# A change to a kernel

A Trainium2 kernel in Tile for eight cores. Each change is traced through the code before it is run; then its result is given, and at the end why.

## The inputs

From the reference program:

~~~python
D_MODEL = 1024
BATCH = 1
SEQ = 256
DEPTH = 2
N_HEADS = 8
KV_HEADS = 2
GROUP = N_HEADS // KV_HEADS
HEAD_DIM = 64
Q_DIM = N_HEADS * HEAD_DIM
KV_DIM = KV_HEADS * HEAD_DIM
WINDOW = 128
BLOCK = 128
NUM_BUCKETS = 32
MAX_DISTANCE = 128
CONV_DIM = 512
CONV_WIDTH = 31
N_BRANCHES = 2
GATE_DIM = N_BRANCHES * D_MODEL
IN_DIM = Q_DIM + 2 * KV_DIM + 2 * CONV_DIM + GATE_DIM
D_FF = 2816
PLE_DIM = 256
NEG_INF = -1e9
kernel_name = "hybrid_gated_swa_conformer_encoder"
_drawn_inputs = setup_float32
def setup_float32(seed: int = 0) -> dict:
    key = jax.random.key(0)
    ks = jax.random.split(key, 26)
    f32 = jnp.float32
    def w(k, shape, fan_in):
        return jax.random.normal(k, shape, f32) * (fan_in ** -0.5)
    def gain(k, shape):
        return 1.0 + 0.02 * jax.random.normal(k, shape, f32)
    L, D = DEPTH, D_MODEL
    return {
        "x": jax.random.normal(ks[0], (BATCH, SEQ, D), f32),
        "p": jax.random.normal(ks[1], (DEPTH, BATCH, SEQ, PLE_DIM), f32),
        "rel_bias": 0.1 * jax.random.normal(ks[2], (NUM_BUCKETS, N_HEADS), f32),
        "norm_ffn1": gain(ks[3], (L, D)),
        "w_ffn1_in": w(ks[4], (L, D, 2 * D_FF), D),
        "w_ffn1_out": w(ks[5], (L, D_FF, D), D_FF),
        "norm_mix": gain(ks[6], (L, D)),
        "w_in": w(ks[7], (L, D, IN_DIM), D),
        "q_norm": gain(ks[8], (L, HEAD_DIM)),
        "k_norm": gain(ks[9], (L, HEAD_DIM)),
        "sink": 0.5 * jax.random.normal(ks[10], (L, N_HEADS), f32),
        "conv_w": w(ks[11], (L, CONV_WIDTH, CONV_DIM), CONV_WIDTH),
        "conv_b": 0.02 * jax.random.normal(ks[12], (L, CONV_DIM), f32),
        "conv_ln_g": gain(ks[13], (L, CONV_DIM)),
        "conv_ln_b": 0.02 * jax.random.normal(ks[14], (L, CONV_DIM), f32),
        "w_attn_out": w(ks[15], (L, Q_DIM, D), Q_DIM),
        "w_conv_out": w(ks[16], (L, CONV_DIM, D), CONV_DIM),
        "w_o": w(ks[17], (L, D, D), D),
        "norm_ffn2": gain(ks[18], (L, D)),
        "w_ffn2_in": w(ks[19], (L, D, 2 * D_FF), D),
        "w_ffn2_out": w(ks[20], (L, D_FF, D), D_FF),
        "norm_pe": gain(ks[21], (L, D)),
        "w_pe_gate": w(ks[22], (L, D, D), D),
        "w_pe_proj": w(ks[23], (L, PLE_DIM, D), PLE_DIM),
    }
def setup_float32(seed=0):
    import zlib
    import numpy as np
    out = dict(_drawn_inputs(seed))
    spreads = {}
    factors = {'rel_bias': 8.0,
     'norm_ffn1': 5.686,
     'norm_mix': 6.101,
     'q_norm': 8.0,
     'k_norm': 8.0,
     'sink': 8.0,
     'conv_b': 14.215,
     'conv_ln_g': 18.909,
     'conv_ln_b': 24.563,
     'norm_ffn2': 6.232,
     'norm_pe': 64.0}
    for name, (base, spread) in spreads.items():
        noise = np.random.default_rng([zlib.crc32(name.encode()), seed]).standard_normal(out[name].shape)
        drawn = base * np.exp(spread * noise) if base else spread * noise
        out[name] = __import__('jax').numpy.asarray(drawn.astype(out[name].dtype))
    for name, factor in factors.items():
        out[name] = (out[name] * factor).astype(out[name].dtype)
    return out
def setup_inputs():
    return {k: jnp.asarray(v).astype(jnp.bfloat16) for k, v in setup_float32(0).items()}
~~~

## The kernel

This version passes the check below. Parts that the changes do not touch are left out, as marked.

~~~python
import math
from concourse import bass, mybir
from concourse.masks import make_identity
F32 = mybir.dt.float32
BF = mybir.dt.bfloat16
H16 = mybir.dt.float16
ACTF = mybir.ActivationFunctionType
OP = mybir.AluOpType
AX = mybir.AxisListType
G = [list(range(8))]
AXES = ("core_a", "core_b", "hbm")
NEG = -1.0e9
L = 2
D = 1024
FF = 352
NH = 2
T = 256 // NH
C = T // 8
C2, K1, K0 = 0.37550057, -3.33447552, 4.99758791
MAGIC = 0x5F375A86
def input_shard_spec():
    return {
        "w_ffn1_out": (None, AXES, None),
        "w_ffn2_out": (None, AXES, None),
        "conv_w": (None, None, AXES),
        "conv_b": (None, AXES),
        "rel_bias": (None, AXES),
        "sink": (None, AXES),
    }
def bucket_ranges():
    large = [(8, 8, 11), (9, 12, 15), (10, 16, 22), (11, 23, 31), (12, 32, 45),
             (13, 46, 63), (14, 64, 90), (15, 91, 128)]
    res = []
    for n in range(8):
        res.append((n, -n, -n))
        if n:
            res.append((16 + n, n, n))
    for b, lo, hi in large:
        res.append((b, -hi, -lo))
        res.append((16 + b, lo, hi))
    return res
def kernel(tc, ins, outs):
    nc = tc.nc
    out = outs[0]
    with (
# ... lines 46 to 50 left out
        tc.tile_pool(name="dr", bufs=1, space=bass.MemoryType.DRAM) as dp,
        tc.manual_schedule(engines={mybir.EngineType.PE, mybir.EngineType.Activation, mybir.EngineType.DVE,
                                    mybir.EngineType.SP, mybir.EngineType.Pool}),
    ):
        def load(dst, src, eng=None):
            return (eng or nc.sync).dma_start(out=dst, in_=src)
        def big(name):
            return pp.tile([128, 512], F32, name=name, tag="big", bufs=3)
        def wide(name, dt=F32, w=512):
            return pp.tile([128, w], dt, name=name, tag="fo", bufs=2)
        def small(name, w=256):
            return pp.tile([128, 512], F32, name=name, tag="sm", bufs=2)[:, 0:w]
        def tpt(name, w, dt=H16):
            return pp.tile([128, w], dt, name=name, tag="tp", bufs=1)
        xt = cp.tile([128, 2, D], BF, name="xt")
        for j in range(2):
            load(xt[:, j, :], ins["x"][0, j * 128:(j + 1) * 128, :], nc.scalar)
        grow = cp.tile([80, 128], BF, name="grow")
# ... lines 69 to 71 left out
        def ld_g(i, eng):
            load(grow[goff[i]:goff[i + 1], :], gsrc[i], eng)
# ... lines 74 to 77 left out
        wz = cp.tile([128, 256], BF, name="wz")
        nc.vector.memset(wz[:], 0.0)
        def warm(n):
            t = pp.tile([128, 512], F32, name="warm", tag="tp", bufs=1)
            for i in range(n):
                nc.tensor.matmul(t[:, 0:256], wz[:, 0:128], wz[:], start=True, stop=True)
        warm(12)
        ident = cp.tile([128, 128], BF, name="ident")
        make_identity(nc, ident[:])
        flip = cp.tile([128, 128], BF, name="flip")
# ... lines 88 to 90 left out
        RX = []
        def bufs(nm, shape, dt=H16, n=NH):
            return [ap_.tile(shape, dt, name=f"{nm}{h}", tag=f"{nm}{h}") for h in range(n)]
# ... lines 94 to 100 left out
        fin = ap_.tile([64, 8, D], BF, name="fin")
# ... lines 102 to 108 left out
        def sem(t):
            return left.pop()
        W = {}
        PIECES = {}
        def w_cols(name, key, layer, pieces, width):
            t = wp.tile([128, 8, width], BF, name=f"{name}{layer}", tag=name, bufs=1)
# ... lines 115 to 126 left out
        def w_rows(name, key, layer, kt, nk=1):
            t = wp.tile([128, kt, D], BF, name=f"{name}{layer}", tag=name, bufs=1)
            src = ins[key][layer]
            full = src.shape[0] // 128
            lst = []
            for k in range(0, full, nk):
                n = min(nk, full - k)
                lst.append((t[:, k:k + n, :], src[k * 128:(k + n) * 128, :].rearrange("(k p) f -> p k f", p=128)))
            if full < kt:
                rem = src.shape[0] - full * 128
                lst.append((t[0:rem, full, :], src[full * 128:, :]))
            W[name, layer], PIECES[name, layer] = t, lst
        def declare(name, l):
            if name in ("f1i", "f2i"):
                w_cols(name, f"w_ffn{name[1]}_in", l, [(pid * FF, FF), (pid * FF + 2816, FF)], 2 * FF)
            elif name == "win":
                w_cols("win", "w_in", l, [(pid * 64, 64), (kv * 64 + 512, 64), (pid * 64 + 768, 64),
                                          (kv * 64 + 640, 64), (pid * 64 + 1280, 64), (pid * 256 + 1792, 256)], 576)
            else:
                key, kt = dict(f1o=("w_ffn1_out", 3), f2o=("w_ffn2_out", 3), wao=("w_attn_out", 4), wco=("w_conv_out", 4),
                               wo=("w_o", 8), wpp=("w_pe_proj", 2), wpg=("w_pe_gate", 8))[name]
                w_rows(name, key, l, kt)
        stream = [(name, l) for l in range(L) for name in ("f1i", "f1o", "win", "wao", "wco", "wo", "f2i", "wpp", "f2o", "wpg")]
        rest = []
        def fetch(n, gate=None):
            for i in range(n):
                if not rest:
                    declare(*stream[0])
                    rest.extend(PIECES[stream.pop(0)])
                d = load(*rest.pop(0))
                if i == 0 and gate is not None:
                    tc.add_manual_dep(
                        d.ins, gate.ins.name,
                        mybir.DependencyInfo(mybir.DependencyClass.Sync, mybir.DependencyReason.DATA),
                        reason="weights queue behind the exchange")
        fetch(8 + 3)
        xo = cp.tile([32, D], BF, name="xo")
        for h in range(NH):
            load(xo[h * C:(h + 1) * C, :], ins["x"][0, bass.ds(pid * C + h * T, C), :])
        rb = cp.tile([33, 1], BF, name="rb")
# ... lines 167 to 170 left out
        bidx = cp.tile([33, 512], BF, name="bidx")
# ... lines 172 to 174 left out
        prow = cp.tile([33, 1], F32, name="prow")
        nc.gpsimd.iota(prow[:], pattern=[[0, 1]], base=0, channel_multiplier=1, allow_small_or_imprecise_dtypes=True)
        hot = cp.tile([33, 512], BF, name="hot")
        nc.gpsimd.tensor_scalar(hot[:], bidx[:], prow[:, 0:1], None, OP.is_equal)
        crow = cp.tile([36, 128], BF, name="crow")
# ... lines 180 to 188 left out
        sinkb = cp.tile([128, L], BF, name="sinkb")
        load(sinkb[:], ins["sink"].rearrange("l o -> o l").to_broadcast([128, L]), nc.gpsimd)
        fetch(7)
        po = cp.tile([32, L, 256], BF, name="po")
# ... lines 193 to 195 left out
        def const(name, v, w=1, dt=F32):
            t = cp.tile([128, w], dt, name=name)
            nc.vector.memset(t[:], v)
            return t
# ... lines 200 to 206 left out
        ident_f = cp.tile([128, 128], F32, name="ident_f")
        nc.vector.tensor_copy(ident_f[:], ident[:])
        ident_q = cp.tile([128, 128], F32, name="ident_q")
        nc.vector.tensor_scalar_mul(ident_q[:], ident[:], 0.25)
        ident16 = cp.tile([128, 128], H16, name="ident16")
        nc.vector.tensor_copy(ident16[:], ident[:])
        i2 = cp.tile([128, 128], BF, name="i2")
# ... lines 214 to 216 left out
        xT = [ap_.tile([128, 8, 8, C], H16, name=f"xT_{h}") for h in range(NH)]
        tps, rs0 = [], []
        ss = cp.tile([128, 2], F32, name="ss")
        ones_f = const("ones_f", 1.0, 128)
        for h in range(NH):
# ... lines 222 to 225 left out
            if h == 0:
                gps0 = tpt("gps0", 96, BF)
                nc.tensor.transpose(gps0[:, 0:16], grow[0:16, :], ident[0:16, 0:16])
                g0 = cp.tile([128, 16], F32, name="g0")
                nc.vector.tensor_scalar_mul(g0[:], gps0[:, 0:16], C2 / 8.0)
            sq = tp.tile([128, D], BF, name="sq0", tag="snd", bufs=2)
            nc.scalar.activation(sq[:], xt[:, h, :], ACTF.Square, scale=1.0 / 32.0, accum_out=ss[:, h:h + 1])
        def x_gain(h):
            v = tps[h][:].rearrange("p (k r c) -> p k r c", k=8, c=C)
            for q in range(2):
                nc.vector.tensor_tensor(
                    xT[h][:, :, 4 * q:4 * q + 4, :].rearrange("p r k c -> p k r c"), v[:, 4 * q:4 * q + 4],
                    g0[:, 4 * q:4 * q + 4].unsqueeze(2).unsqueeze(3).to_broadcast([128, 4, 8, C]), OP.mult)
        toep = cp.tile([128, 384], BF, name="toep")
        def bias_strip(hot):
            sps = tpt("sps", 512, F32)
            nc.tensor.matmul(sps[0:1, :], rb[:], hot[:], start=True, stop=True)
            strip = cp.tile([1, 512], BF, name="strip")
            nc.scalar.copy(strip[:], sps[0:1, :])
            sdr = dp.tile([1, 512], BF, name="sdr")
            load(sdr[:], strip[:], nc.gpsimd)
            return lambda: load(toep[:], bass.AP(sdr[:].tensor, sdr[:].offset, [[1, 128], [1, 384]]), nc.gpsimd)
        def x_rows():
            x, r = (tp.tile([128, 2], F32, name=nm, bufs=1) for nm in ("msx", "rsx"))
            nc.vector.tensor_scalar_add(x[:], ss[:], 1e-6)
            for step in rsqrt_steps(r[:], x[:], 2, 1, "rx", 1):
                step()
            dg = []
            for h in range(NH):
                d = tp.tile([128, 128], F32, name=f"rdg{h}", bufs=1)
                nc.vector.tensor_scalar_mul(d[:], ident_f[:], r[:, h:h + 1])
                dg.append(d)
            return dg
        def x_scale(dg):
            ps = small("rsp")
            for h in range(NH):
                nc.tensor.matmul(ps[:, h * T:(h + 1) * T], ones_f[:], dg[h][:], start=True, stop=True)
            for h in range(NH):
                r = tp.tile([128, 8, C], F32, name=f"rs0_{h}", bufs=1)
                nc.scalar.copy(r[:].rearrange("p r c -> p (r c)"), ps[:, h * T:(h + 1) * T])
                rs0.append(r)
        I32 = mybir.dt.int32
        def rsqrt_steps(out_, x, n, shift, nm, b=2):
            y, m, a, t = (tp.tile([128, n], F32, name=f"{nm}_{i}", bufs=b) for i in "ymat")
            return [
                lambda: nc.vector.tensor_scalar(y[:].bitcast(I32), x.bitcast(I32), -0.5, float(MAGIC + (shift << 23)), OP.mult, OP.add),
                lambda: nc.vector.tensor_tensor(m[:], y[:], y[:], OP.mult),
                lambda: nc.vector.scalar_tensor_tensor(a[:], m[:], 0.25 ** shift, x, OP.mult, OP.mult),
                lambda: nc.vector.scalar_tensor_tensor(t[:], a[:], K1, a[:], OP.add, OP.mult),
                lambda: nc.vector.scalar_tensor_tensor(out_, t[:], K0, y[:], OP.add, OP.mult)]
        def rsqrt_to(out_, x, n, shift, nm, b=2, between={}):
            for i, step in enumerate(rsqrt_steps(out_, x, n, shift, nm, b)):
                if i in between:
                    between[i]()
                op = step()
            return op
        res = [None] * NH
        def xchg(cc, dst_tile, dst, src, sem, pat):
            kw = dict(repeat="R p f -> S p R f") if pat == "ag" else dict(rearrange="R p S f -> S p R f")
            inc = cc.remote_dma_broadcast_einops(dst, src, remote_sem=sem, **kw)
            cc.wait_inc(sem, inc, acquire=[dst_tile[:]])
        class Ffn:
            def __init__(self, l, which, h, u, rs):
                self.wi, self.wo = W[f"f{which}i", l], W[f"f{which}o", l]
                self.u, self.rs, self.ps, self.gu, self.b = u, rs, {}, {}, {}
                self.hid = tp.tile([128, 3, T], H16, name="hid")
            def mm(self, m, parts=(0, 1), ks=range(8), tile=None):
                rows = 128 if m < 2 else 96
                if m not in self.ps:
                    self.ps[m] = (tile or big)("gu")
                for s in parts:
                    for k in ks:
                        nc.tensor.matmul(self.ps[m][0:rows, s * T:(s + 1) * T],
                                         self.wi[:, k, s * FF + m * 128:s * FF + m * 128 + rows],
                                         self.u[:, :, k, :], start=(k == 0 and s == 0), stop=(k == 7 and s == 1))
            def scale(self, m):
                rows = 128 if m < 2 else 96
                gu = tp.tile([128, 2, T], H16, name="gu")
                nc.vector.tensor_tensor(
                    gu[0:rows].rearrange("p s (r c) -> p s r c", c=C),
                    self.ps[m][0:rows, 0:2 * T].rearrange("p (s r c) -> p s r c", s=2, c=C),
                    self.rs[0:rows].unsqueeze(1).to_broadcast([rows, 2, 8, C]), OP.mult)
                th = tp.tile([128, T], H16, name="th")
                nc.scalar.activation(th[0:rows], gu[0:rows, 0, :], ACTF.Tanh, scale=2.0)
                b = tp.tile([128, T], H16, name="fb")
                nc.vector.tensor_tensor(b[0:rows], gu[0:rows, 0, :], gu[0:rows, 1, :], OP.mult)
                self.gu[m], self.b[m] = th, b
            def hidden(self, m):
                rows = 128 if m < 2 else 96
                nc.vector.scalar_tensor_tensor(self.hid[0:rows, m, :], self.gu[m][0:rows], 1.0, self.b[m][0:rows],
                                               OP.add, OP.mult)
            def out(self, m, tile=None):
                rows = 128 if m < 2 else 96
                if m == 0:
                    self.po = [(tile or wide)("fo") for _ in range(2)]
                for d in range(8):
                    nc.tensor.matmul(self.po[d // 4][:, (d % 4) * T:(d % 4 + 1) * T],
                                     self.wo[0:rows, m, d * 128:(d + 1) * 128], self.hid[0:rows, m, :],
                                     start=(m == 0 and d % 4 == 0), stop=(m == 2 and d % 4 == 3))
            def send(self, cc, sem, recv):
                snd = tp.tile([128, 8, 8, C], H16, name="snd", tag="snd", bufs=2)
                for q in range(2):
                    dst = snd[:, :, 4 * q:4 * q + 4, :].rearrange("p s e c -> p e s c")
                    src = self.po[q][:].rearrange("p (e s c) -> p e s c", e=4, c=C)
                    if q == 0:
                        nc.vector.tensor_copy(dst, src)
                    else:
                        op = nc.scalar.copy(dst, src)
                xchg(cc, recv, recv[:], snd[:].rearrange("p s k c -> p s (k c)"), sem, "a2a")
                return op
        def new_res(h):
            return ap_.tile([128, 8, C], F32, name=f"res{h}", tag=f"res{h}", bufs=2)
        def keep_res(h, hp, scale):
            r = new_res(h)
            nc.vector.tensor_scalar_mul(r[:], hp, scale)
            res[h] = r
        def reduce_start(h):
            ps = small("red")
            nc.tensor.matmul(ps[:, 0:T], ident_q[:], res[h][:].rearrange("p k c -> p (k c)"), start=True, stop=False)
            return ps
        def reduce_mm(ps, recv):
            for s in range(8):
                nc.tensor.matmul(ps[:, 0:T], ident[:], recv[:, s, :], start=False, stop=(s == 7))
            return ps[:, 0:T].rearrange("p (k c) -> p k c", c=C)
        done = {}
        def scaled(hp, g):
            hg = tp.tile([128, 8, C], H16, name="hg")
            done["hg"] = nc.vector.tensor_tensor(hg[:], hp, g.unsqueeze(2).to_broadcast([128, 8, C]), OP.mult)
            return hg
        def send_u(cc, hg, u, sem):
            xchg(cc, u, u[:].rearrange("p r k c -> p r (k c)"), hg[:].rearrange("p k c -> p (k c)"), sem, "ag")
        def squares(hp, scale):
            sq = tp.tile([128, 8, C], BF, name="sq")
            nc.scalar.activation(sq[:], hp, ACTF.Square, scale=scale)
            return sq
        def stat_mm(sql):
            ps = small("ms")
            for i, sq in enumerate(sql):
                for k in range(8):
                    done["ms"] = nc.tensor.matmul(ps[:, i * C:(i + 1) * C], ones_d[:], sq[:, k, :], start=(k == 0), stop=(k == 7))
            return ps
        def stat_ms(ps):
            st = tp.tile([128, 1, C], F32, name="stm")
            return st, nc.vector.tensor_scalar_add(st[:, 0, :], ps[:, 0:C], 1e-6)
        def stat(ps, n, shift):
            st = tp.tile([128, 2, n], F32, name="st")
            nc.vector.tensor_scalar_add(st[:, 1, :], ps[:, 0:n], 1e-6)
            op = rsqrt_to(st[:, 0, :], st[:, 1, :], n, shift, "rq")
            return st, op
        def stat_steps(ps, n, shift):
            st = tp.tile([128, 2, n], F32, name="st")
            return st, [lambda: nc.vector.tensor_scalar_add(st[:, 1, :], ps[:, 0:n], 1e-6)] + rsqrt_steps(
                st[:, 0, :], st[:, 1, :], n, shift, "rq")
        def send_s(cc, st, sbuf, sem):
            xchg(cc, sbuf, sbuf[:].rearrange("p r s c -> p r (s c)"), st[:, 0:1, :].rearrange("p s c -> p (s c)"), sem, "ag")
        def hview(ap):
            return ap.rearrange("p (h r c) -> p h r c", h=NH, c=C)
        def sview(snd, slot):
            return snd[:, :, slot, :].rearrange("p r (h c) -> p h r c", h=NH)
        class Mix:
            def __init__(self, l, u, s2):
                self.l, self.u, self.s2 = l, u, s2
                self.win = W["win", l]
                self.qk, self.vg, self.gp = big("qk"), big("vg"), big("gp")
                self.spec = dict(qk=(self.qk, 0, 0, 128), gat=(self.vg, 256, 256, 64), vv=(self.vg, 0, 128, 128),
                                 g0=(self.gp, 0, 320, 128), g1=(self.gp, 256, 448, 128))
                self.rsj = tp.tile([128, 256], F32, name="rsj", bufs=1)
                self.msb = tp.tile([128, 256], BF, name="msb", bufs=1)
                self.snd = tp.tile([128, 8, 4, 32], H16, name="msnd", bufs=1)
                def t(nm, n, dt=H16):
                    return tp.tile([n, 256], dt, name=nm, bufs=1)
                self.sq, self.rs, self.gaz, self.vvs = t("qsq", 128, BF), t("qrs", 128, F32), t("gaz", 64), t("vvs", 128)
                self.qk0 = tp.tile([128, T], F32, name="qk0", bufs=1)
                self.gac, self.gsg = t("gac", 64), t("gsg", 64)
                self.kn, self.qn, self.gz = t("kn", 64), t("qn", 64), [t(f"gz{i}", 128) for i in range(2)]
            def proj(self, which, h):
                ps, o, lo, n = self.spec[which]
                for k in range(8):
                    nc.tensor.matmul(ps[0:n, o + h * T:o + (h + 1) * T], self.win[:, k, lo:lo + n], self.u[h][:, :, k, :],
                                     start=(k == 0), stop=(k == 7))
            def mean_squares(self, h):
                nc.vector.tensor_copy(self.msb[:, h * T:(h + 1) * T].rearrange("p (r c) -> p r c", c=C), self.s2[h][:, :, 0, :])
            def scales(self, h):
                src = self.s2[h][:, :, 0, :]
                sl = slice(h * T, (h + 1) * T)
                lg = tp.tile([128, T], F32, name="lgj")
                nc.scalar.activation(lg[:].rearrange("p (r c) -> p r c", c=C), src, ACTF.Ln)
                nc.scalar.activation(self.rsj[:, sl], lg[:], ACTF.Exp, scale=-0.5, bias=lns[:])
            def bias(self):
                self.sc = [wide(f"s{j}") for j in range(2)]
                for j in range(2):
                    nc.tensor.matmul(self.sc[j][:, 256:257], ident[:], sinkb[:, self.l:self.l + 1], start=True, stop=True)
                    nc.tensor.matmul(self.sc[j][:, 0:256], flip[:], toep[:, 128:384] if j == 0 else toep[:, 0:256],
                                     start=True, stop=False)
            def keep_qk(self):
                nc.vector.tensor_copy(self.qk0[:], self.qk[:, 0:T])
            def square(self, h):
                sl = slice(h * T, (h + 1) * T)
                nc.scalar.activation(self.sq[:, sl], self.qk0[:] if h == 0 else self.qk[:, sl], ACTF.Square)
            def norm_mm(self, h):
                sl = slice(h * T, (h + 1) * T)
                self.nps = tpt("qms", 512, F32)
                nc.tensor.matmul(self.nps[:, 0:T], epsm[:], self.msb[:, sl], start=True, stop=False)
                nc.tensor.matmul(self.nps[:, 0:T], bd[:], self.sq[:, sl], start=False, stop=True)
            def norm_and_glu(self, h):
                sl = slice(h * T, (h + 1) * T)
                lg = tp.tile([128, T], F32, name="lg", bufs=1)
                nc.scalar.activation(lg[:], self.nps[:, 0:T], ACTF.Ln)
                e = tp.tile([64, T], F32, name="se")
                nc.scalar.activation(e[:], self.gac[:, sl], ACTF.Exp, scale=-1.0)
                nc.scalar.activation(self.rs[:, sl], lg[:], ACTF.Exp, scale=-0.5)
                ln = tp.tile([64, T], F32, name="sl")
                nc.scalar.activation(ln[:], e[:], ACTF.Ln, bias=1.0)
                nc.scalar.activation(self.gsg[:, sl], ln[:], ACTF.Exp, scale=-1.0)
            def glu_logits(self, h):
                sl = slice(h * T, (h + 1) * T)
                self.row_scaled(self.gaz, self.vg[:, 256:512], h)
                nc.vector.tensor_scalar_max(self.gac[:, sl], self.gaz[:, sl], -80.0)
            def glu(self, h):
                sl = slice(h * T, (h + 1) * T)
                o = 15 + h * T
                cpad = cpads[self.l]
                nc.vector.tensor_tensor(cpad[0:64, o:o + T], self.vvs[0:64, sl], self.gsg[:, sl], OP.mult)
                nc.vector.tensor_copy(cpad[64:128, o - 1:o + T - 1], cpad[0:64, o:o + T])
            def row_scaled(self, out_, ps, h):
                sl = slice(h * T, (h + 1) * T)
                n = out_.shape[0]
                nc.vector.tensor_tensor(out_[0:n, sl], ps[0:n, sl], self.rsj[0:n, sl], OP.mult)
            def values(self, h):
                self.row_scaled(self.vvs, self.vg[:, 0:256], h)
            def heads(self, h):
                sl = slice(h * T, (h + 1) * T)
                src = self.qk0[:] if h == 0 else self.qk[:, sl]
                for t, p0 in ((self.kn, 64), (self.qn, 0)):
                    nc.vector.scalar_tensor_tensor(t[:, sl], src[p0:p0 + 64, :], qkg[p0:p0 + 64, self.l:self.l + 1],
                                                   self.rs[p0:p0 + 64, sl], OP.mult, OP.mult)
            def finish(self, cc, sem, recv):
                l, snd, proj, sc, vvs = self.l, self.snd, self.proj, self.sc, self.vvs
                proj("qk", 1)
                self.square(1)
                self.scales(1)
                proj("gat", 1)
                self.norm_mm(1)
                proj("g1", 0)
                self.glu_logits(1)
                self.norm_and_glu(1)
                proj("vv", 1)
                self.heads(1)
                self.values(1)
                proj("g0", 1)
                for j in range(2):
                    nc.tensor.matmul(sc[j][:, 0:256], self.qn[:, j * 128:(j + 1) * 128], self.kn[:], start=False, stop=True)
                self.glu(1)
                vps = tpt("vps", 128)
                for j in range(2):
                    nc.tensor.transpose(vps[:, j * 64:(j + 1) * 64], vvs[64:128, j * 128:(j + 1) * 128], ident16[64:128, 64:128])
                mxs = [tp.tile([128, 3], F32, name="mx") for j in range(2)]
                pes, pns = [], []
                for j in range(2):
                    nc.vector.tensor_reduce(mxs[j][:, 0:1], sc[j][:, 0:257], AX.X, OP.max, negate=True)
                for j in range(2):
                    pe = tp.tile([128, 257], H16, name="pe")
                    nc.scalar.activation(pe[:], sc[j][:, 0:257], ACTF.Exp, bias=mxs[j][:, 0:1], accum_out=mxs[j][:, 1:2])
                    pes.append(pe)
                nc.scalar.preload_act_table_set("exp_and_others")
                cv = small("cv")
                def conv(js):
                    for j in js:
                        nc.tensor.matmul(cv[:], cw[l][:, j, :], cpads[l][:, 2 * j:2 * j + 256], start=(j == 0), stop=(j == 15))
                conv(range(0, 8))
                proj("g1", 1)
                vs = tp.tile([128, 2, 2, 64], H16, name="vs", bufs=1)
                nc.vector.tensor_copy(vs[:], vps[:].rearrange("p (a b) -> p a b", a=2).unsqueeze(2).to_broadcast([128, 2, 2, 64]))
                pT_ = tp.tile([128, 2, 256], H16, name="pT_", bufs=1)
                for j in range(2):
                    mx = mxs[j]
                    nc.vector.reciprocal(mx[:, 2:3], mx[:, 1:2])
                    pn = tp.tile([128, 256], H16, name="pn")
                    nc.vector.tensor_scalar_mul(pn[:], pes[j][:, 0:256], mx[:, 2:3])
                    pns.append(pn)
                for i in range(2):
                    nc.vector.tensor_tensor(self.gz[i][:], self.gp[:, 256 * i:256 * i + 256], self.rsj[:], OP.mult)
                    nc.scalar.activation(sview(snd, 2 + i), hview(self.gz[i][:]), ACTF.Tanh, scale=0.5)
                if l == 0:
                    conv_taps(0, range(14, 16), nc.vector)
                conv(range(8, 11))
                tps = tpt("ptp", 512)
                for j in range(2):
                    for kj in range(2):
                        o = kj * 256 + j * 128
                        nc.tensor.transpose(tps[:, o:o + 128], pns[j][:, kj * 128:(kj + 1) * 128], ident16[:])
                nc.vector.tensor_copy(pT_[:], tps[:].rearrange("p (a b) -> p a b", a=2))
                conv(range(11, 16))
                ops = small("ops")
                for kj in range(2):
                    nc.tensor.matmul(ops[:], vs[:, kj, :, :].rearrange("p a b -> p (a b)"), pT_[:, kj, :],
                                     start=(kj == 0), stop=(kj == 1))
                nc.scalar.activation(sview(snd, 1), hview(cv[:]), ACTF.Identity, bias=cT[:, 32 + l:33 + l])
                op = nc.vector.tensor_copy(sview(snd, 0), hview(ops[:]))
                xchg(cc, recv, recv[:].rearrange("p r s c -> p r (s c)"), snd[:].rearrange("p r s c -> p r (s c)"), sem, "a2a")
                return op
        def mix_out(l, rv):
            warm(10)
            sq = tp.tile([128, 8, 32], H16, name="csq", bufs=1)
            nc.scalar.activation(sq[:], rv[:, :, 1, :], ACTF.Square, scale=0.25)
            st = small("cst")
            for s in range(8):
# ... lines 533 to 536 left out
            om = tp.tile([128, 4, 32], H16, name="om", bufs=1)
# ... lines 538 to 544 left out
            mean = tp.tile([128, 32], F32, name="mean", bufs=1)
            m2 = tp.tile([128, 32], F32, name="m2", bufs=1)
            nc.vector.tensor_copy(mean[:], st[:, 0:32])
            nc.vector.tensor_tensor(m2[:], st[:, 0:32], mean[:], OP.mult)
            m2e = tp.tile([128, 32], F32, name="m2e", bufs=1)
            nc.vector.tensor_scalar_add(m2e[:], m2[:], -1e-5)
            var = tp.tile([128, 32], F32, name="var", bufs=1)
            nc.vector.scalar_tensor_tensor(var[:], st2[:, 0:32], 16.0, m2e[:], OP.mult, OP.subtract)
            rs = tp.tile([128, 32], F32, name="crs", bufs=1)
            dd = tp.tile([128, 4, 32], F32, name="dd", bufs=1)
            dg = tp.tile([128, 4, 32], F32, name="dg", bufs=1)
            for e in range(2):
                p0, p1 = 64 * e, 64 * e + 64
                nc.gpsimd.tensor_tensor(dd[p0:p1], rv[p0:p1, e:8:2, 1, :],
                                        mean[p0:p1, :].unsqueeze(1).to_broadcast([64, 4, 32]), OP.subtract)
            nc.gpsimd.tensor_tensor(dg[:], dd[:], gT[:, 64 + 4 * l:68 + 4 * l].unsqueeze(2).to_broadcast([128, 4, 32]), OP.mult)
            def gv(ap):
                return ap.rearrange("p (s e c) -> p s e c", e=2, c=32)
            m1 = tp.tile([128, 8, 32], H16, name="m1", bufs=1)
            def gate_attn(q):
                nc.vector.scalar_tensor_tensor(
                    m1[:, 4 * q:4 * q + 4, :].rearrange("p (s e) c -> p s e c", e=2), rv[:, 2 * q:2 * q + 2, 2:4, :], 1.0,
                    gv(ya[:, 128 * q:128 * q + 128]), OP.add, OP.mult)
            rsqrt_to(rs[:], var[:], 32, 0, "rc", 1, {3: lambda: gate_attn(0), 4: lambda: gate_attn(1)})
            z = tp.tile([128, 4, 32], F32, name="z", bufs=1)
            nc.vector.tensor_tensor(z[:], dg[:], rs[:].unsqueeze(1).to_broadcast([128, 4, 32]), OP.mult)
            zb = tp.tile([128, 4, 32], F32, name="zb", bufs=1)
            nc.vector.tensor_tensor(zb[:], z[:], gT[:, 72 + 4 * l:76 + 4 * l].unsqueeze(2).to_broadcast([128, 4, 32]), OP.add)
            sg = tp.tile([128, 4, 32], F32, name="zs", bufs=1)
            nc.scalar.activation(sg[:], zb[:], ACTF.Tanh, scale=2.0)
            cs = tp.tile([128, 4, 32], H16, name="cs", bufs=1)
            nc.vector.scalar_tensor_tensor(cs[:], sg[:], 1.0, zb[:], OP.add, OP.mult)
            ps = small("hps")
            for h in range(NH):
                nc.tensor.matmul(ps[:].rearrange("p (k c) -> p k c", c=32)[:, :, h * C:(h + 1) * C], ident_f[:], res[h][:],
                                 start=(h == 0), stop=False)
            def wo_mm(x, ks, last):
                for k in ks:
                    for d in range(8):
                        nc.tensor.matmul(ps[:, d * 32:(d + 1) * 32], W["wo", l][:, k, d * 128:(d + 1) * 128], x[:, k, :],
                                         start=False, stop=(last and k == 7 and d == 7))
            wo_mm(m1, range(8), False)
            warm(2)
            yc = [wide("yc") for q in range(2)]
            m2c = tp.tile([128, 8, 32], H16, name="m2c", bufs=1)
# ... lines 590 to 593 left out
            for q in range(2):
                nc.vector.scalar_tensor_tensor(
                    m2c[:, 4 * q:4 * q + 4, :].rearrange("p (s e) c -> p s e c", e=2), rv[:, 4 + 2 * q:6 + 2 * q, 2:4, :], 1.0,
                    gv(yc[q][:, 0:128]), OP.add, OP.mult)
                wo_mm(m2c, range(4 * q, 4 * q + 4), q == 1)
            hv = ps[:].rearrange("p (k c) -> p k c", c=32)
            return [hv[:, :, h * C:(h + 1) * C] for h in range(NH)]
        def pe_proj(l):
            ps = wide("prj")
            for d in range(8):
                for k in range(2):
                    nc.tensor.matmul(ps[:, d * 32:(d + 1) * 32], W["wpp", l][:, k, d * 128:(d + 1) * 128], pT[:, l, k, :],
                                     start=(k == 0), stop=(k == 1))
            t = cp.tile([128, 8, 32], F32, name=f"proj{l}")
            nc.scalar.mul(t[:].rearrange("p k c -> p (k c)"), ps[:, 0:256], 0.5)
            return t
        def pe_mm(l, hg, ps=None, ds=range(8)):
            ps = ps or big("zps")
            for d in ds:
                for k in range(8):
                    nc.tensor.matmul(ps[:, d * C:(d + 1) * C], W["wpg", l][:, k, d * 128:(d + 1) * 128], hg[:, k, :],
                                     start=(k == 0), stop=(k == 7))
            return ps
        def pe_gate(l, ps, st):
            z = tp.tile([128, 8, C], F32, name="pz")
            nc.vector.tensor_tensor(z[:], ps[:, 0:T].rearrange("p (k c) -> p k c", c=C),
                                    st[:, 0, :].unsqueeze(1).to_broadcast([128, 8, C]), OP.mult)
            sg = tp.tile([128, 8, C], F32, name="pe_s")
            nc.scalar.activation(sg[:], z[:], ACTF.Tanh, scale=0.5)
            return sg
        def pe_add(sg, p, base, out_):
            q = tp.tile([128, 8, C], F32, name="pq")
            nc.vector.scalar_tensor_tensor(q[:], sg[:], 1.0, p, OP.add, OP.mult)
            return nc.vector.tensor_tensor(out_, q[:], base, OP.add)
        gT = cp.tile([128, 80], F32, name="gT")
        def gain(norm, l):
            return gT[:, 16 * norm + 8 * l:16 * norm + 8 * l + 8]
        u = xT
        for l in range(L):
# ... lines 633 to 636 left out
            if True:
                if l == 0:
                    fa = Ffn(l, 1, 0, u[0], None)
                    fb = Ffn(l, 1, 1, u[1], None)
                    x_gain(0)
                    dg = x_rows()
# ... lines 643 to 657 left out
                    cT = cp.tile([128, 36], F32, name="cT")
                    cw = [cp.tile([128, 16, 128], BF, name=f"cw{ll}") for ll in range(L)]
                    def conv_taps(ll, js, eng):
                        for j in js:
                            c = 15 * ll + j if j < 15 else 30 + ll
                            eng.tensor_scalar_mul(cw[ll][:, j, :], i2[:], cT[:, c:c + 1])
                    fa.out(0, tile=lambda n: small(n, 512))
                    fa.out(1)
                    xps = pp.tile([128, 1024], BF, name="xps", tag="big", bufs=3)
                    for k in range(8):
                        nc.tensor.transpose(xps[:, k * 32:(k + 1) * 32], xo[:, k * 128:(k + 1) * 128], ident[0:32, 0:32])
                    for h in range(NH):
                        r = new_res(h)
                        nc.scalar.copy(r[:], xps[:, 0:256].rearrange("p (k c) -> p k c", c=32)[:, :, h * C:(h + 1) * C])
                        res[h] = r
                    gps = pp.tile([128, 1024], BF, name="gps", tag="big", bufs=3)
# ... lines 674 to 679 left out
                    fb.scale(0)
                    gate = fa.send(cc, sem(r1[0]), r1[0])
                    load_toep()
                    fetch(2, gate)
                    fb.scale(1)
                    fb.hidden(0)
# ... lines 686 to 690 left out
                    qkg = cp.tile([128, L], F32, name="qkg")
                    nc.vector.tensor_copy(qkg[:], cT[:, 34:36])
                    nc.vector.tensor_scalar_mul(qkg[0:64, :], cT[0:64, 34:36], 0.125)
                    conv_taps(0, range(3), nc.vector)
                else:
                    fb.mm(0, parts=(0,))
                    fa.out(0)
                    fb.mm(0, parts=(1,))
                    fa.out(1)
                    fa.out(2)
                    gate = fa.send(cc, sem(r1[0]), r1[0])
                    fetch(2, gate)
                    fb.scale(0)
                    fb.mm(1)
# ... lines 705 to 712 left out
                if l:
# ... lines 714 to 716 left out
                    fb.hidden(1)
                    st, gate = stat_ms(pm)
                fb.hidden(2)
                keep_res(0, pr, 4.0)
                fb.out(0)
                fb.out(1)
                if not l:
                    pm = stat_mm([sqa])
                fb.out(2)
                if not l:
                    st, gate = stat_ms(pm)
                send_s(cc, st, s2[0], sem(s2[0]))
                fetch(1, done["ms"])
                gate = fb.send(cc, sem(r1[1]), r1[1])
                nc.scalar.preload_act_table_set("natural_log_exp_and_others")
                fetch(2, gate)
                prb = reduce_start(1)
                if l == 0:
                    pps = tpt("pps", 128, BF)
                    for ll in range(L):
                        for k in range(2):
                            o = (2 * ll + k) * 32
                            nc.tensor.transpose(pps[:, o:o + 32], po[:, ll, k * 128:(k + 1) * 128], ident[0:32, 0:32])
                    pT = cp.tile([128, L, 2, 32], BF, name="pT")
                    nc.vector.tensor_copy(pT[:].rearrange("p l k c -> p (l k c)"), pps[:])
                    conv_taps(0, range(3, 10), nc.vector)
                mx = Mix(l, u2, s2)
                mx.proj("qk", 0)
                mx.keep_qk()
                if l == 0:
                    conv_taps(0, range(10, 14), nc.vector)
                mx.square(0)
                mx.proj("gat", 0)
                mx.mean_squares(0)
                mx.scales(0)
                prb = reduce_mm(prb, r1[1])
                mx.proj("vv", 0)
                hg = scaled(prb, gain(1, l))
                send_u(cc, hg, u2[1], sem(u2[1]))
                sqb = squares(prb, 4.0)
                mx.norm_mm(0)
                mx.glu_logits(0)
                mx.norm_and_glu(0)
                mx.proj("g0", 0)
                pm = stat_mm([sqb])
                mx.bias()
                mx.values(0)
                st, _ = stat_ms(pm)
                send_s(cc, st, s2[1], sem(s2[1]))
                mx.heads(0)
                keep_res(1, prb, 4.0)
                mx.mean_squares(1)
                mx.glu(0)
                fetch(10, done["ms"])
                gate = mx.finish(cc, sem(rm), rm)
                fetch(12, gate)
                if not last:
                    conv_taps(1, range(8), nc.vector)
                hps = mix_out(l, rm)
                for h in range(NH):
                    hg = scaled(hps[h], gain(2, l))
                    send_u(cc, hg, u3[h], sem(u3[h]))
                sql = [squares(hps[h], 1.0) for h in range(NH)]
                fetch(1, done["hg"])
                warm(7)
                pm = stat_mm(sql)
                prj = pe_proj(l)
                st, gate = stat(pm, 2 * C, 1)
                send_s(cc, st, s3, sem(s3))
                fetch(6, gate)
                for h in range(NH):
                    keep_res(h, hps[h], 1.0)
                if not last:
                    prg = tp.tile([128, 8, 32], F32, name="prg", bufs=1)
                    nc.vector.tensor_tensor(prg[:], prj[:], gain(0, l + 1).unsqueeze(2).to_broadcast([128, 8, 32]), OP.mult)
                    conv_taps(1, range(8, 16), nc.gpsimd)
                warm(2)
            if True:
                fa = Ffn(l, 2, 0, u3[0], s3[:, :, 0, 0:C])
# ... lines 796 to 805 left out
                fb.mm(0, parts=(1,))
                gate = fa.send(cc, sem(r2[0]), r2[0])
                fetch(4 if last else 7, gate)
                fb.scale(0)
                fb.mm(1)
# ... lines 811 to 824 left out
                pm = stat_mm([sqa])
                gate = fb.send(cc, sem(r2[1]), r2[1])
                if not last:
                    fetch(4, gate)
                st, _ = stat(pm, C, 6)
                def prescale(h):
                    if last:
                        return None
                    t = tp.tile([128, 8, C], F32, name="rg")
                    nc.vector.tensor_tensor(t[:], res[h][:], gain(0, l + 1).unsqueeze(2).to_broadcast([128, 8, C]), OP.mult)
                    return t
                def fin_add(h, sg):
                    o = tp.tile([128, 8, C], BF, name="fin")
                    pe_add(sg, prj[:, :, h * C:(h + 1) * C], res[h][:], o[:])
                    return o
                def fin_send(h, o, copies):
                    p0, p1 = 32 * h, 32 * h + C
                    fs = tp.tile([128, D], BF, name="fsn", tag="snd", bufs=2)
                    for q in range(2):
                        fps = wide("fps", BF, 512)
                        for k in range(4):
                            nc.tensor.transpose(fps[p0:p1, k * 128:(k + 1) * 128], o[:, 4 * q + k, :], ident[:])
                        op = copies[q](fs[p0:p1, q * 512:(q + 1) * 512], fps[p0:p1, :])
                    inc = cc.remote_dma_broadcast_einops(fin[p0:p1], fs[p0:p1], remote_sem=fin_sems[h], repeat="R p f -> S p R f")
                    cc.wait_inc(fin_sems[h], inc, acquire=[fin[p0:p1]])
                    return op
                def next_send(h, sg, rg):
                    hg = tp.tile([128, 8, C], H16, name="hg")
                    done["hg"] = pe_add(sg, prg[:, :, h * C:(h + 1) * C], rg[:], hg[:])
                    send_u(cc, hg, u4[h], sem(u4[h]))
                def next_res(h, sg):
                    r = new_res(h)
                    pe_add(sg, prj[:, :, h * C:(h + 1) * C], res[h][:], r[:])
                    res[h] = r
                    return squares(r[:], 1.0)
                prb = reduce_start(1)
                zp = pe_mm(l, hga)
                rga = prescale(0)
                warm(3)
                sga = pe_gate(l, zp, st)
                if not last:
                    next_send(0, sga, rga)
                    fetch(3, done["hg"])
                prb = reduce_mm(prb, r2[1])
                hgb = scaled(prb, gain(3, l))
                sqb = squares(prb, 4.0)
                if last:
                    o = fin_add(0, sga)
                    warm(5)
                    zp = pe_mm(l, hgb, None, range(4))
                    pmb = stat_mm([sqb])
                    pe_mm(l, hgb, zp, range(4, 8))
                    stb, steps = stat_steps(pmb, C, 6)
                    for step in steps:
                        step()
                    fin_send(0, o, (nc.scalar.copy, nc.scalar.copy))
                    sgb = pe_gate(l, zp, stb)
                    keep_res(1, prb, 4.0)
                    warm(16)
                    o = fin_add(1, sgb)
                    last_op = fin_send(1, o, (nc.vector.tensor_copy, nc.scalar.copy))
                else:
                    sq = next_res(0, sga)
                    warm(6)
                    zp = pe_mm(l, hgb, None, range(4))
                    pm = stat_mm([sq, sqb])
                    pe_mm(l, hgb, zp, range(4, 8))
                    x = tp.tile([128, 2 * C], F32, name="stx", bufs=1)
                    stb = tp.tile([128, 1, 2 * C], F32, name="stb", bufs=1)
                    nc.vector.tensor_scalar(x[:, 0:C], pm[:, 0:C], 1e-6, 1024.0, OP.add, OP.mult)
                    nc.vector.tensor_scalar_add(x[:, C:2 * C], pm[:, C:2 * C], 1e-6)
                    steps = rsqrt_steps(stb[:, 0, :], x[:], 2 * C, 6, "rb", 1)
                    steps[0]()
                    keep_res(1, prb, 4.0)
                    steps[1]()
                    steps[2]()
                    steps[3]()
                    gate = steps[4]()
                    rgb = prescale(1)
                    send_s(cc, stb[:, :, 0:C], s4[0], sem(s4[0]))
                    sgb = pe_gate(l, zp, stb[:, :, C:2 * C])
                    next_send(1, sgb, rgb)
                    fetch(4, done["hg"])
                    sq = next_res(1, sgb)
                    warm(3)
                    fa = Ffn(l + 1, 1, 0, u4[0], s4[0][:, :, 0, :])
                    fa.mm(0)
                    fa.mm(1)
                    pm = stat_mm([sq])
                    fa.mm(2)
                    st, b_ = stat_steps(pm, C, 1)
                    fa.scale(0)
                    b_[0]()
# ... lines 918 to 923 left out
                    b_[4]()
                    gate = b_[5]()
                    fa.hidden(1)
                    fa.hidden(2)
                    send_s(cc, st, s4[1], sem(s4[1]))
                    fetch(2, gate)
                    fb = Ffn(l + 1, 1, 1, u4[1], s4[1][:, :, 0, :])
        everything.__exit__(None, None, None)
        for h in range(NH):
            d = nc.sync.dma_start(out=out[0, h * T:(h + 1) * T, :].rearrange("(r p) f -> p r f", p=C), in_=fin[32 * h:32 * h + C])
            if h == 0:
                tc.add_manual_dep(d.ins, last_op.ins.name,
# ... lines 936 to 938 left out
~~~

## The check

Each version is built for the chip and then run in the instruction-level simulator with its race detector on. The run must end, and the outputs must be finite and agree with the reference within bounds. A version can fail by a data race, a semaphore race, a deadlock, NaN or inf, wrong values, a read of memory that it has not written, or a refusal by the build. The simulator fills memory that was never written with NaN and refuses most reads of bytes that still belong to an earlier tile. Tile gives a tile its slot at its first write; tiles of one tag take their slots in the order in which the code first writes them, while other ready work may be reordered; a deadlock over slots is found when the kernel is built.

## Change 1, to the kernel above

~~~diff
--- before.py
+++ after.py
@@ -469,6 +469,7 @@
                 proj("g1", 0)
                 self.glu_logits(1)
                 self.norm_and_glu(1)
+                nc.scalar.preload_act_table_set("exp_and_others")
                 proj("vv", 1)
                 self.heads(1)
                 self.values(1)
@@ -487,35 +488,35 @@
                     pe = tp.tile([128, 257], H16, name="pe")
                     nc.scalar.activation(pe[:], sc[j][:, 0:257], ACTF.Exp, bias=mxs[j][:, 0:1], accum_out=mxs[j][:, 1:2])
                     pes.append(pe)
-                nc.scalar.preload_act_table_set("exp_and_others")
+                proj("g1", 1)
                 cv = small("cv")
                 def conv(js):
                     for j in js:
                         nc.tensor.matmul(cv[:], cw[l][:, j, :], cpads[l][:, 2 * j:2 * j + 256], start=(j == 0), stop=(j == 15))
-                conv(range(0, 8))
-                proj("g1", 1)
-                vs = tp.tile([128, 2, 2, 64], H16, name="vs", bufs=1)
-                nc.vector.tensor_copy(vs[:], vps[:].rearrange("p (a b) -> p a b", a=2).unsqueeze(2).to_broadcast([128, 2, 2, 64]))
-                pT_ = tp.tile([128, 2, 256], H16, name="pT_", bufs=1)
+                def gate(i):
+                    nc.vector.tensor_tensor(self.gz[i][:], self.gp[:, 256 * i:256 * i + 256], self.rsj[:], OP.mult)
+                    nc.scalar.activation(sview(snd, 2 + i), hview(self.gz[i][:]), ACTF.Tanh, scale=0.5)
+                conv(range(0, 13))
+                gate(0)
+                if l == 0:
+                    conv_taps(0, range(14, 16), nc.vector)
                 for j in range(2):
                     mx = mxs[j]
                     nc.vector.reciprocal(mx[:, 2:3], mx[:, 1:2])
                     pn = tp.tile([128, 256], H16, name="pn")
                     nc.vector.tensor_scalar_mul(pn[:], pes[j][:, 0:256], mx[:, 2:3])
                     pns.append(pn)
-                for i in range(2):
-                    nc.vector.tensor_tensor(self.gz[i][:], self.gp[:, 256 * i:256 * i + 256], self.rsj[:], OP.mult)
-                    nc.scalar.activation(sview(snd, 2 + i), hview(self.gz[i][:]), ACTF.Tanh, scale=0.5)
-                if l == 0:
-                    conv_taps(0, range(14, 16), nc.vector)
-                conv(range(8, 11))
+                gate(1)
+                vs = tp.tile([128, 2, 2, 64], H16, name="vs", bufs=1)
+                nc.vector.tensor_copy(vs[:], vps[:].rearrange("p (a b) -> p a b", a=2).unsqueeze(2).to_broadcast([128, 2, 2, 64]))
+                pT_ = tp.tile([128, 2, 256], H16, name="pT_", bufs=1)
                 tps = tpt("ptp", 512)
                 for j in range(2):
                     for kj in range(2):
                         o = kj * 256 + j * 128
                         nc.tensor.transpose(tps[:, o:o + 128], pns[j][:, kj * 128:(kj + 1) * 128], ident16[:])
                 nc.vector.tensor_copy(pT_[:], tps[:].rearrange("p (a b) -> p a b", a=2))
-                conv(range(11, 16))
+                conv(range(13, 16))
                 ops = small("ops")
                 for kj in range(2):
                     nc.tensor.matmul(ops[:], vs[:, kj, :, :].rearrange("p a b -> p (a b)"), pT_[:, kj, :],
@@ -726,7 +727,7 @@
                 if not l:
                     st, gate = stat_ms(pm)
                 send_s(cc, st, s2[0], sem(s2[0]))
-                fetch(1, done["ms"])
+                fetch(2 if l else 1, done["ms"])
                 gate = fb.send(cc, sem(r1[1]), r1[1])
                 nc.scalar.preload_act_table_set("natural_log_exp_and_others")
                 fetch(2, gate)
@@ -767,9 +768,9 @@
                 keep_res(1, prb, 4.0)
                 mx.mean_squares(1)
                 mx.glu(0)
-                fetch(10, done["ms"])
+                fetch(9 if l else 10, done["ms"])
                 gate = mx.finish(cc, sem(rm), rm)
-                fetch(12, gate)
+                fetch(11 if l else 12, gate)
                 if not last:
                     conv_taps(1, range(8), nc.vector)
                 hps = mix_out(l, rm)
@@ -837,7 +838,7 @@
                     o = tp.tile([128, 8, C], BF, name="fin")
                     pe_add(sg, prj[:, :, h * C:(h + 1) * C], res[h][:], o[:])
                     return o
-                def fin_send(h, o, copies):
+                def fin_send(h, o, copies, between=None):
                     p0, p1 = 32 * h, 32 * h + C
                     fs = tp.tile([128, D], BF, name="fsn", tag="snd", bufs=2)
                     for q in range(2):
@@ -845,6 +846,8 @@
                         for k in range(4):
                             nc.tensor.transpose(fps[p0:p1, k * 128:(k + 1) * 128], o[:, 4 * q + k, :], ident[:])
                         op = copies[q](fs[p0:p1, q * 512:(q + 1) * 512], fps[p0:p1, :])
+                        if between and q == 0:
+                            between()
                     inc = cc.remote_dma_broadcast_einops(fin[p0:p1], fs[p0:p1], remote_sem=fin_sems[h], repeat="R p f -> S p R f")
                     cc.wait_inc(fin_sems[h], inc, acquire=[fin[p0:p1]])
                     return op
@@ -877,10 +880,11 @@
                     stb, steps = stat_steps(pmb, C, 6)
                     for step in steps:
                         step()
-                    fin_send(0, o, (nc.scalar.copy, nc.scalar.copy))
-                    sgb = pe_gate(l, zp, stb)
+                    gates = []
+                    fin_send(0, o, (nc.scalar.copy, nc.scalar.copy), lambda: gates.append(pe_gate(l, zp, stb)))
+                    sgb, = gates
                     keep_res(1, prb, 4.0)
-                    warm(16)
+                    warm(9)
                     o = fin_add(1, sgb)
                     last_op = fin_send(1, o, (nc.vector.tensor_copy, nc.scalar.copy))
                 else:
@@ -902,6 +906,7 @@
                     gate = steps[4]()
                     rgb = prescale(1)
                     send_s(cc, stb[:, :, 0:C], s4[0], sem(s4[0]))
+                    fetch(1, gate)
                     sgb = pe_gate(l, zp, stb[:, :, C:2 * C])
                     next_send(1, sgb, rgb)
                     fetch(4, done["hg"])
~~~

### Trace

1. The hunks in order.
- `finish`, first part: a second `preload_act_table_set("exp_and_others")` position, now after `norm_and_glu(1)`; the old one after the `pe` loop goes.
- `finish`, middle: `proj("g1", 1)` moves ahead of `cv = small("cv")`; `conv` is split 0..12 and 13..15 instead of 0..7, 8..10, 11..15; a local `gate(i)` replaces the loop over `self.gz`; `conv_taps(0, range(14, 16))` moves; `vs` and `pT_` move after `gate(1)`. Touches `gp` (tag "big"), `cv` (tag "sm"), `vps` and `ptp` (tag "tp", one slot), `cw[0]`.
- Fetch counts: 1 to 2, 10 to 9 and 12 to 11 when `l` is 1.
- `fin_send`: a `between` callback after the first copy.
- Last tail: `pe_gate` runs inside `fin_send`; `warm(16)` becomes `warm(9)`.
- Not-last tail: an added `fetch(1, gate)` after `send_s` to `s4[0]`.

2. Does the earlier table load leave a function without its table? After `norm_and_glu(1)` the Activation queue holds `pe` Exp twice, then Tanh from `gate(0)` and `gate(1)`, then Identity. The Trainium skill's ScalarE page lists exp and tanh together in `exp_and_others`, with cheap functions as filler in every set. The last Ln is `ln` inside `norm_and_glu(1)`, before the preload; `scales(1)` is earlier still. `heads`, `values` and `glu` are Vector work. No Ln follows in `finish`, so the load is rightly placed.

3. Is each `cw` tap written before its matmul reads it? For `l == 0`, taps 0..2, 3..9 and 10..13 are written before `finish`: `range(3)`, `range(3, 10)`, `range(10, 14)`. `conv(range(0, 13))` reads 0..12. Taps 14 and 15 are written after it and before `conv(range(13, 16))`. Tap 13 came from `range(10, 14)`. For `l == 1`, `conv_taps(1, range(8))` and `range(8, 16)` were both issued in layer 0. All sixteen are covered and each is used once: 13 + 3 = 16.

4. Accumulation flags of `cv`. `start` at j 0, `stop` at j 15, one tile of 512 fp32, which is one bank. Between the halves PE runs the transposes into `ptp`, which is another tile and bank. `ops = small("ops")` is allocated after j 15. So no other `start` clears the bank of `cv`. The two "sm" slots: `cv` and `ops`, with the earlier "sm" tiles `ms` and `red` already read by `keep_res(1, prb)` and `stat_ms(pm)` before `finish`. This order has not changed.

5. Does the early `proj("g1", 1)` harm `gp`? The `gp` bank holds g0 at columns 0..255 and g1 at 256..511. `proj("g0", 0)`, `proj("g1", 0)`, `proj("g0", 1)` have run, and `proj("g1", 1)` writes 384..511. Each group is complete, eight matmuls, before the next begins, and a later `start` clears bits, not data. All four groups precede `gate(0)`, which reads 0..255, in program order. In the new order g1,1 is still before any read of `gp`, so a Vector read in the same bank waits on PE. The long `conv(0..12)` sits behind it in PE, in a different bank. Clean.

6. The tag "tp" with one slot: `vps` is written by transposes before the score reduction; its reader is the `vs` copy. The next "tp" tile is `ptp`, first written by the transposes after that copy. Vector order is: `gate(0)` multiply, taps 14 and 15 (l 0), `reciprocal`/`pn` twice, `gate(1)` multiply, `vs` copy, then the `pT_` copy. PE reaches `ptp` after `conv(0..12)` and waits for the `vs` copy. Does that copy wait on PE work behind `ptp`? `vs` reads `vps`, done long before. `gate(i)` needs g1,1, also before. `pn` needs `pes` from Activation. The Activation queue is pe, pe, Tanh 0, Tanh 1, Identity. Tanh 0 needs the `gate(0)` multiply, which needs only `gp` and `rsj`. `reciprocal` needs `accum_out` of pe, ahead of both Tanh. No cycle. `warm` also uses "tp", but none lies between `vps` and `ptp`.

7. Name clash: `gate` inside `finish` is a local function. Does it shadow anything? In `finish`, `gate` is not otherwise read, and the function returns `op`. The kernel-level `gate = mx.finish(...)` takes `op`, an instruction, so `fetch(.., gate)` still gets `.ins`. `snd`, `self` and `l` are closure names defined at the top of `finish`. `self.gz` views have shape [128, 256], as before.

8. Fetch counts. Weight tiles have `bufs=1` per tag, so a load of layer 1 into a tag waits for the layer 0 readers to finish. Pieces follow the order of `stream` whatever the counts; only the place of issue on the SP queue changes. In layer 0, the old totals are unchanged up to the not-last tail, where one piece is added. Then `fetch(4)` and `fetch(2)` follow. In layer 1: 2+9+11 = 22 against 1+10+12 = 23. So the overall sum is +1 (tail), +1, −1, −1 = 0. At the end of the stream the position matches the old one again.

9. Does the advance of one piece bring a load in front of one it must not block? Pieces per layer by `w_rows` with nk=1: f1o 3 (w_ffn1_out sharded to 352 rows: 2 + remainder), wao 4, wco 4, wo 8, wpp 2, f2o 3, wpg 8. f1i, f2i and win rest on `w_cols`, whose body is left out; the prefix `fetch(8 + 3)` suggests f1i 8 and f1o 3. Taking win as 7, a layer is 8+3+7+4+4+8+8+2+3+8 = 55. Visible layer 0 counts: 11, 7, 2, then 1, 2, 10, 12, 1, 6, 7, 4 = 63, some left-out lines aside; then 3 (next_send), 4, 2, giving 72 = 55 + 17 at the layer boundary. Pieces 56..66 are f1i and f1o of layer 1, 67.. are win.

10. The added `fetch(1, gate)` occurs after 63 + 3 = 66, so it takes piece 67, the first win piece of layer 1; the `fetch(4)` then takes 68..71 and the `fetch(2)` 72 and 73, all win. Slots: f1o and win of layer 0 had their last readers in `fb.out(2)` and `mx.finish` long before, so no load waits on future work. `declare` at piece 67 happens before `Mix` reads `W["win", 1]`. `W["f1i", 1]` and `W["f1o", 1]`, needed by `Ffn(l + 1, 1, 0, ...)`, are declared by piece 65.

11. Can a layer 1 load now meet a tag still waiting on a reader behind it? Entering layer 1 at 73, old 72, with all seven win pieces issued, as 73 = 55+18; `fetch(2, gate)` after `fa.send` gives 75. Then `fetch(2)` takes wao 76, 77, and two more 78, 79; old had 74, then 75 and 77. Old and new positions before `mx.proj`: 77 and 79. New `fetch(9)` to 88, old 87: wao, wco through 81, then wo 82..88. Wo of layer 0 was last read by `mix_out(0)`. `fetch(11)` reaches 99 in both. So the two meet, and win for `mx.proj("qk", 0)` is present. Later counts are identical; the stream does not run dry at an earlier call.

12. `gate` in that fetch is `steps[4]()`, the Vector instruction that writes `stb`; it has `.ins`, since `rsqrt_steps` lambdas return the instruction, as in `gate = b_[5]()`. The load waits for Vector; Vector up to there waits on `pm` and `x`, not on this load. No cycle.

13. `fin_send(0)` with the callback. `pe_gate` reads `zp` ("big") and `stb`, both finished in code beforehand: `pe_mm(..., range(4, 8))` and all `steps` precede. The Activation order becomes copy q0, Tanh, copy q1. Tanh waits on the Vector multiply, which waits on PE `zp` and on `stb`; none needs copy q1. `wide("fps")` has two slots in "fo", so the q1 transposes need no slot freed by the Tanh. `gates` gets one element, since `between` runs only at q 0; `sgb, = gates` unpacks it.

14. `send` slots ("snd", two): `fs` for h 0 and h 1, unchanged. `keep_res(1, prb)` follows and precedes `fin_add(1)`, which reads `res[1]`. `hgb` and `sqb` read `prb` earlier. `fin_send(1)` passes no callback. `warm(9)` writes only its "tp" tile, read by nobody.

15. `warm` against "tp": its slot comes after earlier "tp" tiles are released. In the last tail none is pending. SBUF does not grow: `vs`, `pT_`, `pn` and `pz` keep their shapes and tags. The tag `pe` (pool default not printed) and `pn` keep their write order.

16. The riskiest new access is the `ptp` slot handover, closed by the `vs` copy standing before the transposes in code with all its inputs earlier in PE order. Next is the shifted weight stream, which stays in order and rejoins the old count at 99. The left-out `w_cols` split is the main uncertainty, but the shift is one piece. Nothing found alters a value or an order; the forecast is a pass.

Verdict before the run: it passes the check (chance of passing: 90 in 100).

### Result

The version passed the check.

## Why change 1 passed

A near version read memory that it had not written, or went out of bounds:

~~~text
concourse.bass_interp.WorkerFailure: Worker process crashed during simulation: 1 (exit code 1), 2 (exit code 1), 3 (exit code 1), 4 (exit code 1), 5 (exit code 1), 6 (exit code 1), 7 (exit code 1), 8 (exit code 1)
Worker 1 raised RuntimeError: Attempt to read data for sbuf tensor wpg1_2648 (id: 330) accessed memory that's potentially conflicting with
- wpg0_1252 (line 128, id: 168)
(The other workers' errors are in this exception's `raised`, and on stderr.)
~~~

From that version to this one:

~~~diff
--- before.py
+++ after.py
@@ -728,5 +728,5 @@
                     st, gate = stat_ms(pm)
                 send_s(cc, st, s2[0], sem(s2[0]))
-                fetch(1, done["ms"])
+                fetch(2 if l else 1, done["ms"])
                 gate = fb.send(cc, sem(r1[1]), r1[1])
                 nc.scalar.preload_act_table_set("natural_log_exp_and_others")
~~~

The easiest break is the weight stream's total. `fetch(n)` issues only the next `n` entries, in stream order, and no use of a weight checks that its load was issued, so a deficit falls on the stream's last entry, `("wpg", 1)`.

Change 1 adds `fetch(1, gate)` in the layer 0 tail (+1) and takes one piece each from `fetch(9 if l else 10, done["ms"])` and `fetch(11 if l else 12, gate)` in layer 1 (−2). `fetch(2 if l else 1, done["ms"])` adds the missing +1, so the net is 0 and the last load is still issued.

The near version differs only there: `fetch(1, done["ms"])` leaves it one piece short. `wpg1` shares the single slot of tag `wpg` (`bufs=1`) with `wpg0`, so an unloaded slice still belongs to `wpg0`. That fits the message, a read of `wpg1_2648` conflicting with `wpg0_1252`; the slice is likely k = 7, in `pe_mm`, though the message names neither. The deciding rule comes from the code's counts and the checker's refusal of bytes still owned by an earlier tile. On a chip the matmul would likely use layer 0's slice; not run.

The trace in hindsight. The forecast was right. Step 8 decided it: "+1 (tail), +1, −1, −1 = 0" is correct, and the near version's sum is −1. One remark is false: step 16's "the shift is one piece". By step 11's own counts the stream is two pieces ahead, 77 against 75 and 79 against 77, from `fetch(2 if l else 1, done["ms"])` until `fetch(9 if l else 10, done["ms"])`. Recounted: 63 visible pieces, then 66, 73 at the layer boundary against 72, and 99 in both versions after `mx.finish`'s following fetch.

Steps 9 to 11 rest on left-out `w_cols` (8 pieces each assumed for f1i and f2i, 7 for win) and on left-out lines. The visible fetches end at 110, the assumed total of two layers. Step 8's comparison with the old total does not need these counts. The result settles that the stream reaches its end. Step 16 ranked the `ptp` handover first; the near run shows the stream's tail was the sharper risk.

To carry over. When a change moves counted prefetches between call sites, sum the changes over all layers and check that the stream's last piece is still issued; with a one-slot weight tag, a missing piece leaves the earlier layer's bytes to be read.
